# A change to a kernel

A Trainium2 kernel in raw Bass. Each change is traced through the code before it is run; then its result is given, and at the end why.

## The inputs

From the reference program:

~~~python
D_MODEL = 1024
BATCH = 1
SEQ = 1024
DEPTH = 2
N_EVEN = (DEPTH + 1) // 2
N_ODD = DEPTH // 2
MLA_HEADS = 8
MLA_NOPE = 64
MLA_ROPE = 32
MLA_V = 64
MLA_Q_RANK = 256
MLA_KV_RANK = 128
MLA_WIDTH = MLA_HEADS * MLA_V
ROPE_BASE = 10000.0
Q_BLOCK = 128
S5_WIDTH = 256
S5_GROUP = 16
S5_GROUPS = S5_WIDTH // S5_GROUP
S5_STATE = 64
DT_MIN = 1e-3
DT_MAX = 1e-1
GLA_HEADS = 4
GLA_KEY_WIDTH = D_MODEL // 2
GLA_WIDTH = D_MODEL
GLA_DK = GLA_KEY_WIDTH // GLA_HEADS
GLA_DV = GLA_WIDTH // GLA_HEADS
GLA_GATE_RANK = 16
GLA_GATE_NORM = 16.0
GLA_CHUNK = 64
EVEN_SPLITS = (MLA_Q_RANK, MLA_KV_RANK, MLA_ROPE, MLA_WIDTH, S5_WIDTH, S5_WIDTH)
EVEN_IN = sum(EVEN_SPLITS)
EVEN_MIX = MLA_WIDTH + S5_WIDTH
ODD_SPLITS = (GLA_KEY_WIDTH, GLA_KEY_WIDTH, GLA_WIDTH, GLA_GATE_RANK, GLA_WIDTH)
ODD_IN = sum(ODD_SPLITS)
ODD_MIX = GLA_WIDTH
DEEPNORM_ALPHA = (2 * DEPTH) ** 0.25
DEEPNORM_BETA = (8 * DEPTH) ** -0.25
LN_EPS = 1e-5
RMS_EPS = 1e-6
~~~

The reference program's inputs, by name, type and shape:

~~~text
x: float32 [1, 1024, 1024]
positions: int32 [1, 1024]
ln_g: float32 [2, 1024]
ln_b: float32 [2, 1024]
even_w_in: float32 [1, 1024, 1440]
mla_q_norm: float32 [1, 256]
mla_kv_norm: float32 [1, 128]
mla_w_uq: float32 [1, 256, 768]
mla_w_ukv: float32 [1, 128, 1024]
s5_a_re: float32 [1, 16, 64]
s5_a_im: float32 [1, 16, 64]
s5_log_dt: float32 [1, 16]
s5_b_re: float32 [1, 16, 64, 16]
s5_b_im: float32 [1, 16, 64, 16]
s5_c_re: float32 [1, 16, 16, 64]
s5_c_im: float32 [1, 16, 16, 64]
s5_d: float32 [1, 256]
s5_w_glu: float32 [1, 256, 256]
s5_b_glu: float32 [1, 256]
even_w_out: float32 [1, 768, 1024]
odd_w_in: float32 [1, 1024, 3088]
gla_w_gk2: float32 [1, 16, 512]
gla_b_gk: float32 [1, 512]
gla_g_norm: float32 [1, 256]
odd_w_out: float32 [1, 1024, 1024]
~~~

## The kernel

This version passes the check below. Parts that the changes do not touch are left out, as marked.

~~~python
import math
from collections import defaultdict
from contextlib import ExitStack
import concourse.bass as bass
from concourse import mybir
import numpy as np
F32 = mybir.dt.float32
BF16 = mybir.dt.bfloat16
F32R = mybir.dt.float32r
I32 = mybir.dt.int32
ALU = mybir.AluOpType
ACT = mybir.ActivationFunctionType
# ... lines 13 to 21 left out
class PsumPlan:
# ... lines 23 to 25 left out
    def give(self, job, *banks):
# ... lines 27 to 29 left out
        nth = self.counts[banks] = self.counts[banks] + 1
        before = {self.last_on[b] for b in banks if b in self.last_on}
        self.jobs[job] = (banks, nth, before)
# ... lines 33 to 63 left out
def hybrid_trunk(nc, x, x_cols, ln_g, ln_b, even_w_in, pos_cols, vec_cols, s5_rows, s5_skip, mla_w_uq,
# ... lines 65 to 68 left out
    H, NOPE, ROPE, VD = 8, 64, 32, 64
# ... lines 70 to 89 left out
    with ExitStack() as ctx:
# ... lines 91 to 316 left out
        x1_back = [sem(f"x1_back{s}") for s in range(4)]
        y_set, y_last_set = sem("y_set"), sem("y_last_set")
        y_stored = sem("y_stored")
        psum = ctx.enter_context(nc.psum_tensor("psum", [P, 8, 512], F32))
        x1_dram = nc.dram_tensor("x1_scratch", [S, D], F32, kind="Internal")
        u_dram = nc.dram_tensor("u_scratch", [W5, LC, NC5], F32, kind="Internal")
        u_chunks = u_dram.ap() if not isinstance(u_dram, bass.AP) else u_dram
        x1_rows = x1_dram.ap() if not isinstance(x1_dram, bass.AP) else x1_dram
        plan = PsumPlan(sem)
        turn, order = [0], list(range(8))
        def ring(*job):
            plan.give(job, order[turn[0] % 8])
            turn[0] += 1
        for i in range(NT):
            ring("gate0", i)
        for i in range(NT):
            ring("ina", i)
        for m in range(2):
            for n in range(2):
                ring("inu", m, n)
        for m in range(2):
            for n in range(2):
                ring("ings", m, n)
        def middle_steps():
            for i in range(NT):
                yield "cT", i
            for q in range(4):
                yield "MT", q
            for q in range(4):
                yield "K", q
            for q in range(4):
                yield "v", q
            for n in range(NT):
                yield "kp", n
                yield "vp", n
            yield "q", 0
            yield "q", 1
            for q in range(4):
                yield "y", q
            yield "qT", 0
            for n in range(4):
                yield "yT", n
            for n in range(4):
                yield "glu", n
            yield "qT", 1
            for n in range(4):
                yield "s", n
        for what, n in middle_steps():
            if what in ("kp", "vp"):
                others = [b for b in range(8) if b not in [plan.bank(("v", q)) for q in range(1, 4)]]
                at_turn = others[(2 * n + (what == "vp")) % len(others)]
                plan.give((what, n // 2, n % 2) if what == "kp" else (what, n), at_turn)
            elif what == "s":
                plan.give(("s", n), n)
            elif what == "glu":
                plan.give((what, n // 2, n % 2), 4 + n)
            elif what in ("q", "qT"):
                ring(what, n, 0)
                ring(what, n, 1)
            elif what == "yT":
                ring(what, n // 2, n % 2)
            else:
                ring(what, n)
        heads = [(2 * p + t, h) for p in range(NT // 2) for h in range(H) for t in range(2)]
        pt_jobs = {}
        count = 0
        for n, (i, h) in enumerate(heads):
            pt_jobs[i, h] = []
            for g in range(i // 4 + 1):
                pt_jobs[i, h].append((count, 4 * g, min(4, i + 1 - 4 * g)))
                count += 1
        STEPS = len(heads) // 2
        cell_of, cell_users = {}, []
        for m in range(STEPS):
            for g in range(heads[2 * m][0] // 4 + 1):
                cell_of[m, g] = len(cell_users)
                cell_users.append((m, g))
        SHORT = [n for n, (i, h) in enumerate(heads) if i < 4]
        def score_banks(n):
            return (n % 4,) if n in SHORT else (2 * (n % 2), 2 * (n % 2) + 1)
# ... lines 397 to 425 stand in the diff
            yield "ob", STEPS // 2 - 1
        for what, n in attention_steps():
            if what in ("q", "qT"):
                plan.give((what, *n), 6)
            elif what == "s":
                plan.give(("s", n), *score_banks(n))
            elif what == "pt":
                for number, _, _ in pt_jobs[heads[n]]:
                    plan.give(("pt", number), 4 + number % 2)
            elif what == "av" and n % 2 == 0:
                plan.give(("o", n // 2), 7)
            elif what == "ob":
                plan.give(("ob", n), 7)
            elif what == "z0":
                plan.give(("z0", 0, 0), 0)
                plan.give(("z0", 0, 1), 1)
            elif what == "gT":
                plan.give(("gT", n), 6)
        turn[0] = 2
        for i in range(NT):
            if i:
                ring("z0", i, 0)
                if i >= 2:
                    ring("x1T", i - 2, 1)
                ring("z0", i, 1)
                ring("x1T", i - 1, 0)
        ring("x1T", NT - 2, 1)
        def x1_halves(i):
            if i == NT:
                return [(NT - 1, 0), (NT - 1, 1)]
            return [(j, half) for j, half in ((i - 2, 1), (i - 1, 0)) if j >= 0] + ([(i - 1, 1)] if i == NT - 1 else [])
        plan.give(("gk", 0), 0)
        plan.give(("q1", 0), 1)
        plan.give(("k1", 0), 2)
        plan.give(("x1T", NT - 1, 0), 3)
        plan.give(("x1T", NT - 1, 1), 4)
        plan.give(("gk", 1), 5)
        for h in range(GH + 1):
            for m in range(2 * h, 2 * h + 2 if h < GH else 0):
                plan.give(("gate", m), 6 + m % 2)
            for m in range(max(1, 2 * h - 1), min(2 * h + 1, 2 * GH)):
                plan.give(("q1", m), (2 * m + 1) % 6)
                plan.give(("k1", m), (2 * m + 2) % 6)
        turn[0], order[:] = 0, [5, 0, 6, 7, 1, 2, 3, 4]
        A11, A12, S3, A22, S2, S1, S4 = range(7)
        ADDS_TO = (A12, A22, S1, S4)
        NVG = 56
        BLOCKS = {"A11": ((0, 0),), "A12": ((1, 0),), "S4": ((1, 1),),
                  "T3": ((1, 1), (0, 1)), "T2": ((0, 0),), "T4": ((1, 0),), "T1": ((1, 1),)}
        VG_LOADS = ([("A11", n) for n in range(4, 8)] + [("A12", n) for n in range(8, 16)]
                    + [("T3", n) for n in range(16, 20)]
                    + [pair for n in range(20, 24) for pair in (("T3", n), ("T2", n + 4))]
                    + [pair for n in range(24, 28) for pair in (("T4", n), ("T2", n + 4))]
                    + [("T4", n) for n in range(28, 32)] + [("T1", n) for n in range(40, 48)]
                    + [("S4", n) for n in range(48, 56)])
        VG_SUMS = [load for load in VG_LOADS if load[0][0] == "T"]
        for product in range(7):
            for name in ("v1", "g1"):
                for t in range(4):
                    if product in ADDS_TO:
                        plan.give((name, product, t), plan.bank((name, product - 1, t)))
                    else:
                        plan.give((name, product, t), order[(name == "g1") * 4 + t])
        def vg_slice(n):
            step_, k = divmod(n, 4)
            return step_ // 2, ("v1", "g1")[step_ % 2], k
        def vg_pieces(load):
            first = sum(len(BLOCKS[what]) for what, _ in VG_LOADS[:VG_LOADS.index(load)])
            return [first + j for j in range(len(BLOCKS[load[0]]))]
        def vg_landed(engine, load):
            for number in vg_pieces(load):
                engine.wait_ge(vg_loaded[number % 6], 16 * (number // 6 + 1))
        def vg_summed(engine, load):
            engine.wait_ge(vg_pool_sum, VG_SUMS.index(load) + 1)
        def vg_raw(n):
            product, name, k = vg_slice(n)
            if product in (S3, S2, S1):
                return block_sum[name, k][:, :]
            load = ({A11: "A11", A12: "A12", A22: "T4", S4: "S4"}[product], n)
            return vg_piece[vg_pieces(load)[0] % 6][:, :]
# ... lines 506 to 532 left out
        def gla_steps():
            yield "kT1", 0
            yield "at", 0
            for i in range(NT + LAG):
                if i + 1 < NT:
                    yield "kT1", i + 1
                    yield "at", i + 1
                if i < NT:
                    if i >= LAG:
                        yield "z1", i - LAG
                    if i >= LAG - 1:
                        yield "yT1", i - LAG + 1
                    if i + 1 < NT:
                        yield "ks", i
                    yield "o", i
                else:
                    if i - LAG + 1 < NT:
                        yield "yT1", i - LAG + 1
                    yield "z1", i - LAG
# ... lines 552 to 642 left out
        def _(sp):
# ... lines 644 to 728 left out
            plan.filled(sp, ("pt", pt_jobs[heads[-1]][-1][0]))
            for i in range(NT):
# ... lines 731 to 733 left out
                if i == 1:
                    plan.filled(sp, ("o", STEPS // 2 - 1))
                    wqk_load(0)
                    plan.drained(sp, ("ob", STEPS // 2 - 1))
# ... lines 738 to 772 left out
            for load in VG_LOADS:
                if load in (("T1", 44), ("S4", 51), ("S4", 55)):
                    q = (("T1", 44), ("S4", 51), ("S4", 55)).index(load)
# ... lines 776 to 937 left out
        def _(act):
# ... lines 939 to 973 left out
                 squares_done)
            for n in range(4):
                slice_hi("gs", n)
            for n in range(4, KD):
                slice_hi("u", n)
            for m in range(2):
                for n in range(2):
                    plan.filled(act, ("inu", m, n))
                    step.frees(act.activation(u_rows[:, m, :, n * NC5 // 2:(n + 1) * NC5 // 2],
                                              bank("inu", m, n).rearrange("p (c t) -> p t c", t=LC), ACT.Copy),
                               ("inu", m, n))
            for n in range(4, KD):
                slice_hi("gs", n)
            for m in range(2):
                for n in range(2):
                    plan.filled(act, ("ings", m, n))
                    step.frees(act.activation(gs5[:, m, n * 512:(n + 1) * 512], bank("ings", m, n), ACT.Silu),
                               ("ings", m, n))
            for q in range(4):
                plan.filled(act, ("K", q))
                step.frees(act.activation(Kt[:, 4 * q:4 * q + 4, :, :].rearrange("p g t h -> p (g t h)"),
                                          bank("K", q)[0:GS, :], ACT.Copy), ("K", q))
            act.wait_ge(s5_n2_set, 4)
            act.wait_ge(s5_d_added, 1)
            for i in range(NT):
                p, half = i // 2, i % 2
                plan.filled(act, ("kp", p, half))
                s = slice(half * 512, (half + 1) * 512)
                step(act.activation(kT[0:NOPE, 2 * p, s], bank("kp", p, half)[0:NOPE, :], ACT.Copy))
                step.frees(act.activation(kT[0:NOPE, 2 * p + 1, s], bank("kp", p, half)[NOPE:P, :], ACT.Copy),
                           ("kp", p, half))
                plan.filled(act, ("vp", i))
                pairs = bank("vp", i).rearrange("p (k s d) -> p k s d", k=H // 2, s=2)
                step(act.activation(V[i][:, :, 0:4:3, :], pairs, ACT.Copy))
                step.frees(act.activation(V_raw[i][:, :, 1:3, :], pairs, ACT.Copy), ("vp", i))
            def scaled_queries(n, half):
                plan.filled(act, ("q", n, half))
                step.frees(act.activation(qt[n % 2][:, 4 * half:4 * half + 4, :],
                                          bank("q", n, half)[:, 0:4 * QK].rearrange("p (h d) -> p h d", h=4),
                                          ACT.Copy, scale=SCALE), ("q", n, half))
            for n in range(2):
                scaled_queries(n, 0)
                scaled_queries(n, 1)
            for q in range(4):
                plan.filled(act, ("y", q))
                step.frees(act.activation(Y5[:, :, 4 * q:4 * q + 4, :],
                                          bank("y", q).rearrange("p (g t h) -> p t g h", g=4, t=LC),
                                          ACT.Gelu_apprx_tanh), ("y", q))
            y_turned(act, step, 0, 1)
            y_turned(act, step, 1, 1)
            act.wait_ge(small_loaded, 16 * 3)
            act.wait_ge(kpe_spread, 16 * H)
            act.wait_ge(s5_tt_set, 16 * LC)
            def exponentials(n):
                i, h = heads[n]
                src, place = scores(n)
                act.wait_ge(max_set, n + 1)
                before = n - (4 if n in SHORT else 2)
                if before >= 0:
                    plan.filled(act, ("pt", pt_jobs[heads[before]][-1][0]))
                step.frees(act.activation(prob[:, place:place + (i + 1) * P], src, ACT.Exp, bias=negmax[:, n % 4:n % 4 + 1],
                                          accum_out=rsum[:, i % 2, h:h + 1]), ("s", n))
            for k in range(4):
                job = ("glu", k // 2, k % 2)
                plan.filled(act, job)
                step.frees(act.activation(SGL[:, k, :], bank(*job), ACT.Sigmoid, bias=gla_c[:, 6 + k // 2:7 + k // 2]),
                           job)
            for n in range(4):
                exponentials(n)
            def mix_hi_tile(i):
                cols = slice(i * P, (i + 1) * P)
                plan.drained(act, ("ob", 4 * (i // 2) + 3))
                if i >= 2:
                    plan.filled(act, ("z0", i - 2, 1))
                step(act.activation(mix_hi[i % 2][:, 0:4, :], OT[:, :, cols], ACT.Copy))
                step(act.activation(mix_hi[i % 2][:, 4:6, :], gs5[:, :, cols], ACT.Copy), mix_hi_set)
            def output_parts(j):
                plan.filled(act, ("o", j))
                step.frees(act.activation(o_parts[:, :], bank("o", j), ACT.Copy), ("o", j))
            for what, n in attention_steps():
# ... lines 1054 to 1063 stand in the diff
                        plan.filled(act, ("pt", number))
                        cell = cell_of[n // 2, first // 4]
                        if n % 2 == 0 and cell >= 3:
# ... lines 1067 to 1074 stand in the diff
                    plan.filled(act, ("gT", n))
                    if n >= 2:
                        plan.drained(act, ("ob", n - 2))
                    step.frees(act.activation(gateT[n % 2][:, :], bank("gT", n)[:, 0:2 * P], ACT.Copy), ("gT", n))
            output_parts(STEPS // 2 - 1)
            def low_hi(n):
                s = slice(n * 512, (n + 1) * 512)
                plan.filled(act, ("gk", n))
                step(act.activation(low_parts[0:2 * GR, s], bank("gk", n)[0:2 * GR, :], ACT.Copy))
                step(act.activation(low_parts[4 * GR:6 * GR, s], bank("gk", n)[0:2 * GR, :], ACT.Copy), low_hi_set)
            for i in range(NT + 1):
                if i < NT:
                    act.wait_ge(var_set, i + 1)
                    step(act.activation(stat[:, 20:21], stat[:, 1:2], ACT.Sqrt, bias=eps[:, 0:1]), root_set)
                if i + 2 < NT:
                    mix_hi_tile(i + 2)
                if i == NT:
                    low_hi(0)
                for j, half in x1_halves(i):
                    plan.filled(act, ("x1T", j, half))
                    step(act.activation(x1T_hi[:, 4 * half:4 * half + 4, j * P:(j + 1) * P],
                                        bank("x1T", j, half).rearrange("p (k t) -> p k t", k=4), ACT.Copy),
                         x1_hi_set)
            low_hi(1)
            for h in range(GH + 1):
                if h < GH:
                    for n in range(2):
                        m = 2 * h + n
                        plan.filled(act, ("gate", m))
                        if h:
                            act.wait_ge(scanned, m - 1)
                        step.frees(act.activation(zb[:, n, :], bank("gate", m), ACT.Identity, bias=gla_c[:, h:h + 1]),
                                   ("gate", m))
                        step(act.activation(soft[:, n, :], zb[:, n, :], ACT.Abs))
                    step(act.activation(soft[:, :, :], soft[:, :, :], ACT.Exp, scale=-1.0))
                if h:
                    act.wait_ge(scanned, 2 * h)
                    if h >= 2:
                        act.wait_ge(qk_set, 2 * h - 2)
                    step(act.activation(dec[:, :, 0, :], cum[:, :, :], ACT.Exp, scale=1.0 / 16))
                    step(act.activation(dec[:, :, 1, :], cum[:, :, :], ACT.Exp, scale=-1.0 / 16), decay_set)
                if h < GH:
                    step(act.activation(soft[:, :, :], soft[:, :, :], ACT.Ln, bias=1.0), soft_set)
            for s in range(2):
                act.wait_ge(x1_stored[s], 16 * NT // 2)
            def vg_round(n):
                if n >= 7:
                    vg_done(act, n - 3)
                product = vg_slice(n)[0]
                if product in (A11, A12, S4):
                    vg_landed(act, ({A11: "A11", A12: "A12", S4: "S4"}[product], n))
                elif product == S2:
                    vg_summed(act, ("T2", n - 8))
                else:
                    vg_summed(act, ({S3: "T3", A22: "T4", S1: "T1"}[product], n))
                step(act.activation(vg_hi[n % 3][:, :], vg_raw(n), ACT.Copy), vg_hi_set)
            def rows_round(product, k):
                act.wait_ge(rows_summed, 4 * (S3, S2, S1, S4).index(product) + k + 1)
                if k == 0 and product in (S3, S2):
                    plan.filled(act, ("g1", A11 if product == S3 else S3, 3))
                step(act.activation(x1T_hi[rows_at(product, k)], row_raw(product, k), ACT.Copy), rows_hi_set)
            def product_out(name, product, t):
                job, dst = (name, product, t), {"v1": V1, "g1": SG}[name]
                above, below = ([dst[:, i, cols] for cols in (first_rows, last_rows)] for i in (t, 4 + t))
                out_ = ACT.Silu if name == "g1" else ACT.Copy
                if product == A11:
                    plan.filled(act, job)
                    step.frees(act.activation(above[1], bank(*job), ACT.Copy), job)
                elif product == A12:
                    plan.filled(act, job)
                    step.frees(act.activation(above[0], bank(*job), out_), job)
                elif name == "g1" and product in (S2, S1, S4):
                    plan.drained(act, job)
                    z = {S2: below[0], S1: below[1], S4: above[1]}[product]
                    step(act.activation(z, z, ACT.Silu))
            def w_out1_hi(q, j):
                act.wait_ge(w_out1_loaded, 16 * (q + 1))
                k, n = W1_PARTS[q][0] + j, W1_PARTS[q][1]
                cols = slice(n * 512, (n + 1) * 512)
                step(act.activation(w_out1[1][:, k, cols], w_out1[0][:, k, cols], ACT.Copy,
# ... lines 1155 to 1199 left out
        def _(vec):
# ... lines 1201 to 1386 left out
            for q in range(4):
                cos, sin = chunk_turns(q)
                w, v = (rot[:, j, :].rearrange("p (g c) -> p g c", g=4) for j in range(2))
                h = scans[q % 2]
                if q >= 2:
                    vec.wait_ge(s5_states_set, q - 1)
                plan.filled(vec, ("v", q))
                step(vec.tensor_tensor(w, bank("v", q).rearrange("p (g c) -> p g c", g=4), cos, ALU.mult))
                src = bank("v", q).rearrange("p (g c) -> p g c", g=4)
                step(vec.tensor_tensor(v[0:NS], src[NS:P], sin[NS:P], ALU.mult))
                step.frees(vec.tensor_tensor(v[NS:P], src[0:NS], sin[0:NS], ALU.mult), ("v", q))
                serial(vec.scalar_tensor_tensor(rot[:, 0, :], rot[:, 1, :], sign[:, 0:1], rot[:, 0, :],
                                                ALU.mult, ALU.add))
                for j in range(4):
                    step(vec.tensor_tensor_scan(h[:, j, :], mag8[:, 4 * q + j:4 * q + j + 1].to_broadcast([P, NC5]),
                                                w[:, j, :], 0.0, ALU.mult, ALU.add), s5_scanned if j == 3 else None)
            def queries_turned(n, half):
                plan.filled(vec, ("qT", n, half))
                step.frees(vec.tensor_copy(qTt[:, n % 2, 4 * half:4 * half + 4, :],
                                           bank("qT", n, half)[0:QK, :].rearrange("p (h t) -> p h t", h=4)),
                           ("qT", n, half))
            def score_max(n):
                plan.filled(vec, ("s", n))
                step(vec.tensor_reduce(negmax[:, n % 4:n % 4 + 1], scores(n)[0], AX_X, ALU.max, negate=True), max_set)
            step(vec.tensor_copy(shift[:, 0:VD], ident[:, VD:2 * VD]))
            step(vec.tensor_copy(shift[:, 2 * VD:3 * VD], ident[:, 0:VD]))
            step(vec.tensor_tensor(shift[:, VD:2 * VD], ident[:, 0:VD], ident[:, 0:VD], ALU.subtract))
            vec.wait_ge(kpe_spread, 16 * H)
            vec.wait_ge(s5_tt_set, 16 * LC)
            queries_turned(0, 0)
            queries_turned(0, 1)
            y_turned(vec, step, 0, 0)
            y_turned(vec, step, 1, 0)
            for k in range(4):
                plan.drained(vec, ("yT", k // 2, k % 2))
            for k in range(4):
                m, n = k // 2, k % 2
                s = slice(n * 512, (n + 1) * 512)
                step(vec.tensor_tensor(gs5[:, m, s], gs5[:, m, s], YT[:, m, s], ALU.mult))
            queries_turned(1, 0)
            queries_turned(1, 1)
            for n in range(4):
                score_max(n)
            for k in range(4):
                m, n = k // 2, k % 2
                s = slice(n * 512, (n + 1) * 512)
                plan.drained(vec, ("glu", m, n))
                step(vec.tensor_tensor(gs5[:, m, s], gs5[:, m, s], SGL[:, k, :], ALU.mult), s5_out_set)
            def gate_scaled(j):
                p, k = divmod(j, 4)
                plan.drained(vec, ("s", 4 * j + 3))
                sums, inverses = (t[:, :, 2 * k:2 * k + 2] for t in (rsum, rinv))
                step(vec.reciprocal(inverses, sums))
                block_ = gate[:, k, 2 * p * P:2 * (p + 1) * P].rearrange("p (t h d) -> p t h d", t=2, h=2)
                step(vec.tensor_tensor(block_, block_, inverses.unsqueeze(3).to_broadcast([P, 2, 2, VD]), ALU.mult),
                     gated)
            def output_gated(j):
                p, k = divmod(j, 4)
                plan.filled(vec, ("ob", j))
                plan.drained(vec, ("gT", j))
                cols = slice(2 * p * P, 2 * (p + 1) * P)
                src = bank("ob", j)
                step(vec.tensor_tensor(OT[0:VD, k, cols], src[0:VD, 0:2 * P], gateT[j % 2][0:VD, :], ALU.mult))
                step.frees(vec.tensor_tensor(OT[VD:P, k, cols], src[VD:P, 2 * P:4 * P], gateT[j % 2][VD:P, :],
                                             ALU.mult), ("ob", j))
            def mix_lo_tile(i):
                cols = slice(i * P, (i + 1) * P)
                vec.wait_ge(mix_hi_set, i + 1)
                step(vec.tensor_tensor(OT_lo[:, :, cols], OT[:, :, cols], mix_hi[i % 2][:, 0:4, :].bitcast(F32),
                                       ALU.subtract))
                step(vec.tensor_tensor(gs5_lo[:, :, cols], gs5[:, :, cols], mix_hi[i % 2][:, 4:6, :].bitcast(F32),
                                       ALU.subtract), mix_split)
            def low_lo(n):
                s = slice(n * 512, (n + 1) * 512)
                vec.wait_ge(low_hi_set, n + 1)
                step.frees(vec.tensor_tensor(low_parts[2 * GR:4 * GR, s], bank("gk", n)[0:2 * GR, :],
                                             low_parts[0:2 * GR, s].bitcast(F32), ALU.subtract), ("gk", n))
            for what, n in attention_steps():
                if what == "qT":
                    queries_turned(*n)
# ... lines 1467 to 1480 stand in the diff
            output_gated(STEPS // 2 - 1)
            for i in range(NT + 1):
                if i == NT:
                    low_lo(0)
                if i < NT:
                    vec.wait_ge(xres_loaded[i % 2], 16 * (i // 2 + 1))
                    if i >= 2:
                        vec.wait_ge(x1_stored[i % 2], 16 * (i // 2))
                    layer_norm(zn[:, i % 2, :], x_res[:, i % 2, :], "z0", i, i)
                if i + 2 < NT:
                    mix_lo_tile(i + 2)
                for j, half in x1_halves(i):
                    vec.wait_ge(x1_hi_set, 2 * j + half + 1)
                    at_ = (slice(None), slice(4 * half, 4 * half + 4), slice(j * P, (j + 1) * P))
                    step.frees(vec.tensor_tensor(x1T_lo[at_], bank("x1T", j, half).rearrange("p (k t) -> p k t", k=4),
                                                 x1T_hi[at_].bitcast(F32), ALU.subtract), ("x1T", j, half))
            low_lo(1)
            step(vec.memset(resets[:, :], 1.0))
            step.settle()
            serial(vec.memset(resets[:, :].rearrange("p (c t) -> p c t", t=GC)[:, :, 0:1], 0.0))
            for h in range(GH + 1):
                for n in range(2 if h else 0):
                    m = 2 * h - 2 + n
                    s = slice(n * 512, (n + 1) * 512)
                    vec.wait_ge(decay_set, h)
                    plan.filled(vec, ("q1", m))
                    step.frees(vec.scalar_tensor_tensor(QD[:, h - 1, s], bank("q1", m), GDK ** -0.5, dec[:, n, 0, :],
                                                        ALU.mult, ALU.mult), ("q1", m))
                    plan.filled(vec, ("k1", m))
                    step.frees(vec.tensor_tensor(KI[:, h - 1, s], bank("k1", m), dec[:, n, 1, :], ALU.mult),
                               ("k1", m))
                    step(vec.tensor_copy(ends[:, h - 1, 8 * n:8 * n + 8],
                                         dec[:, n, 0, :].rearrange("p (c t) -> p c t", t=GC)[:, :, GC - 1]), qk_set)
                for n in range(2 if h < GH else 0):
                    vec.wait_ge(soft_set, h + 1)
                    z = zb[:, n, :]
                    serial(vec.scalar_tensor_tensor(z, z, 0.0, soft[:, n, :], ALU.min, ALU.subtract))
                    step(vec.tensor_tensor_scan(cum[:, n, :], resets[:, :], z, 0.0, ALU.mult, ALU.add), scanned)
            step(vec.tensor_tensor(two_ends[:, :, 1:NT], ends[:, :, 1:NCH - 1:2], ends[:, :, 2:NCH:2], ALU.mult),
                 two_ends_set)
            def w_out1_lo(q, j):
                vec.wait_ge(w_out1_hi_set, 4 * q + j + 1)
                k, n = W1_PARTS[q][0] + j, W1_PARTS[q][1]
                cols = slice(n * 512, (n + 1) * 512)
                step(vec.scalar_tensor_tensor(w_out1[2][:, k, cols], w_out1[0][:, k, cols], gla_c[:, 4 + k % 2:5 + k % 2],
                                              w_out1[1][:, k, cols].bitcast(F32), ALU.mult, ALU.subtract), w_out1_split)
            def vg_low(n):
                vec.wait_ge(vg_hi_set, n - 3)
                step(vec.tensor_tensor(vg_lo[n % 3][:, :], vg_raw(n), vg_hi[n % 3][:, :].bitcast(F32), ALU.subtract),
                     vg_split)
            def rows_low(product, k):
                vec.wait_ge(rows_hi_set, 4 * ROW_SUMS.index(product) + k + 1)
                at_ = rows_at(product, k)
                step(vec.tensor_tensor(x1T_lo[at_], row_raw(product, k), x1T_hi[at_].bitcast(F32), ALU.subtract), rows_split)
            def rows_sum(product, k):
                def parts(block_):
                    return (x_[rows_at(block_, k)].bitcast(F32) for x_ in (x1T_hi, x1T_lo))
                if product == S3:
                    (a_hi, a_lo), (b_hi, b_lo), raw, low = parts(A11), parts(A21), s3_raw[:, k, :], s2_raw[:, k, :]
                    step(vec.tensor_tensor(raw, a_hi, b_hi, ALU.subtract))
                    step(vec.tensor_tensor(low, a_lo, b_lo, ALU.subtract))
                    step(vec.tensor_tensor(raw, raw, low, ALU.add), rows_summed)
                elif product == S2:
                    (a_hi, a_lo), raw = parts(A22), s2_raw[:, k, :]
                    step(vec.tensor_tensor(raw, a_hi, s3_raw[:, k, :], ALU.subtract))
                    step(vec.tensor_tensor(raw, raw, a_lo, ALU.add), rows_summed)
                elif product == S1:
                    (a_hi, a_lo), (b_hi, b_lo) = parts(A21), parts(A22)
                    hi, lo = x1_hi_raw[rows_at(S1, k)], x1_lo_raw[rows_at(S1, k)]
                    step(vec.tensor_tensor(hi, a_hi, b_hi, ALU.add))
                    step(vec.tensor_tensor(lo, a_lo, b_lo, ALU.add))
                    step(vec.tensor_tensor(lo, lo, hi, ALU.add), rows_summed)
                else:
                    (a_hi, a_lo), hi, lo = parts(A12), x1_hi_raw[rows_at(S4, k)], x1_lo_raw[rows_at(S4, k)]
                    step(vec.tensor_tensor(hi, a_hi, s2_raw[:, k, :], ALU.subtract))
                    step(vec.tensor_tensor(lo, hi, a_lo, ALU.add), rows_summed)
            def product_sum(name, product, t):
                job, dst = (name, product, t), {"v1": V1, "g1": SG}[name]
                if product in (A11, A12):
                    return
# ... lines 1561 to 1642 left out
        def _(pe):
# ... lines 1644 to 1682 left out
            def gate_tiles(c, k, w):
                for i in range(NT):
                    if i % 4 == 0:
                        pe.wait_ge(xT_split, 2 * k + i // 4 + 1)
                    yield ("gate0", i), 0, 512, True, ([x_[:, i * P:(i + 1) * P] for x_ in x_parts(k)], w)
# ... lines 1688 to 1700 left out
            def queries_turn(n, half):
                pe.wait_ge(q_turned, n + 1)
                turned(("qT", n, half), [(qt[n % 2][:, h, :], QK) for h in range(4 * half, 4 * half + 4)])
            def score(n):
                i, h = heads[n]
                if h % 4 == 0:
                    plan.drained(pe, ("qT", i, h // 4))
# ... lines 1708 to 1719 left out
            for what, n in middle_steps():
# ... lines 1721 to 1763 left out
                elif what == "qT":
# ... lines 1765 to 1815 left out
            for what, n in attention_steps():
# ... lines 1817 to 1821 left out
                elif what == "qT":
# ... lines 1823 to 1825 left out
                elif what == "pt":
                    plan.drained(pe, ("s", n))
                    for number, first, blocks in pt_jobs[heads[n]]:
# ... lines 1829 to 1831 left out
                elif what == "av":
# ... lines 1833 to 1838 left out
                    for k in range(2 * p + 2):
                        if k % 4 == 0:
                            for key in heads[2 * n:2 * n + 2]:
                                plan.drained(pe, ("pt", pt_jobs[key][k // 4][0]))
# ... lines 1843 to 1851 left out
                elif what == "ob":
                    plan.claim(pe, ("ob", n))
                    pe.matmul(bank("ob", n)[0:VD, 0:2 * P], shift[:, 0:VD], o_parts[:, 0:2 * P],
                              start=False, stop=True, skip_group_check=True)
                    pe.matmul(bank("ob", n)[:, 2 * P:4 * P], shift[:, VD:3 * VD], o_parts[:, 2 * P:4 * P],
                              start=False, stop=True, skip_group_check=True).then_inc(plan.full(("ob", n)), 1)
                elif what == "gT":
                    p, k = divmod(n, 4)
                    pe.wait_ge(gated, n + 1)
                    turned(("gT", n), [(gate[:, k, i * P:(i + 1) * P], P) for i in (2 * p, 2 * p + 1)])
# ... lines 1862 to 1904 left out
            def values_gates(n):
# ... lines 1906 to 1912 left out
                if product in ROW_SUMS:
                    pe.wait_ge(rows_split, 4 * ROW_SUMS.index(product) + k + 1)
# ... lines 1915 to 2016 left out
~~~

## The check

Each version is built for the chip and then run in the instruction-level simulator with its race detector on. The run must end, and the outputs must be finite and agree with the reference within bounds. A version can fail by a data race, a semaphore race, a deadlock, NaN or inf, wrong values, a read of memory that it has not written, or a refusal by the build. The simulator fills memory that was never written with NaN and refuses most reads of bytes that still belong to an earlier tile. The race detector takes semaphore waits and drains, with what follows from them, as order. Queue order serves between TensorE's matmuls and transposes, except in the row-tile case below; on another engine it does not order a compute instruction's write after an earlier compute instruction's read, whatever the distance. It also counts as data races, when nothing orders them, two engines on one PSUM bank and 32-partition quadrant, reads included; two matmuls from different row tiles of one tiling mode into one bank and quadrant; and two Pool instructions in which different Q7 cores both read or both write the same 16 partitions, the cores being counted from each operand's start partition. A wait on an engine's compute instruction covers its earlier compute instructions. Most reads of SBUF or PSUM bytes last written under another tensor's name are refused, padding included.

## Change 1, to the kernel above

~~~diff
--- before.py
+++ after.py
@@ -397,29 +397,38 @@
         def scores(n):
             i, b0, w = heads[n][0], score_banks(n)[0], (heads[n][0] + 1) * P
             return psum[:, b0:b0 + len(score_banks(n)), :].rearrange("p a b -> p (a b)")[:, 0:w], b0 * 512
-        OUTPUT_TURNS = [4 * j + (6 if 4 * j + 5 in SHORT else 4) for j in range(STEPS // 2 - 1)]
+        OUTPUT_TURNS = [4 * j + (6 if 4 * j + 3 in SHORT else 4) for j in range(STEPS // 2 - 1)]
         def values_turn(n):
-            return n > 2 and n % 2 == int(n in SHORT)
+            if n % 4 == 1 and n - 2 in SHORT:
+                return (n - 5) // 2, (n - 3) // 2
+            if n % 2 == 0 and n - 2 not in SHORT:
+                return (n - 2) // 2,
+            return ()
+        def queries_at(p, r):
+            places = (3, 4, 5, 7) if p else (0, 1, 3, 4)
+            if p < 3 and r in places:
+                return (2 * p + 2 + places.index(r) // 2, places.index(r) % 2),
+            return ()
         def attention_steps():
             for n, (i, h) in enumerate(heads):
                 p, r = divmod(n, 16)
-                if values_turn(n):
-                    yield "av", (n - 2) // 2
+                for m in values_turn(n):
+                    if m >= 0:
+                        yield "av", m
                 yield "pt", n
-                if n in OUTPUT_TURNS:
-                    yield "gT", OUTPUT_TURNS.index(n)
-                    yield "ob", OUTPUT_TURNS.index(n)
-                if p and r in (1, 2):
-                    yield "qT", (2 * p + r - 1, 1)
-                if p < 3 and r in (10, 11):
-                    yield "qT", (2 * p + r - 8, 0)
-                if p < 3 and r in ((3, 5, 6, 7) if p else (0, 1, 2, 3)):
-                    nth = ((3, 5, 6, 7) if p else (0, 1, 2, 3)).index(r)
-                    yield "q", (2 * p + 2 + nth // 2, nth % 2)
+                if p and r in (0, 1):
+                    yield "qT", (2 * p + r, 1)
+                if p < 3 and r in (9, 11):
+                    yield "qT", (2 * p + 2 + (r == 11), 0)
+                for key in queries_at(p, r):
+                    yield "q", key
                 if n + 4 in SHORT:
                     yield "s", n + 4
                 if n + 2 < len(heads) and n + 2 not in SHORT:
                     yield "s", n + 2
+                if n in OUTPUT_TURNS:
+                    yield "gT", OUTPUT_TURNS.index(n)
+                    yield "ob", OUTPUT_TURNS.index(n)
             yield "av", STEPS - 1
             yield "gT", STEPS // 2 - 1
             yield "z0", 0
@@ -1054,10 +1063,8 @@
                 if what == "q":
                     scaled_queries(*n)
                 elif what == "pt":
-                    if n % 2 == 0 and n >= 4:
+                    if n % 2 == 0 and n + 1 not in SHORT:
                         exponentials(n + 1)
-                    if n in OUTPUT_TURNS:
-                        output_parts(OUTPUT_TURNS.index(n))
                     if n == 2:
                         act.wait_ge(s5_out_set, 4)
                     for number, first, blocks in pt_jobs[heads[n]]:
@@ -1067,8 +1074,12 @@
                             values_done(act, *cell_users[cell - 3])
                         (hi, _), source = prob_blocks(n, number, first, blocks)
                         step(act.activation(hi, source, ACT.Copy), prob_hi_set)
-                    if n % 2 and 4 <= n + 1 < len(heads):
+                    if 4 <= n + 3 and n + 3 in SHORT:
+                        exponentials(n + 3)
+                    if n % 2 and n + 1 < len(heads) and n + 1 not in SHORT:
                         exponentials(n + 1)
+                    if n in OUTPUT_TURNS:
+                        output_parts(OUTPUT_TURNS.index(n))
                     if n in (58, 60):
                         mix_hi_tile((n - 58) // 2)
                 elif what == "gT":
@@ -1467,14 +1478,18 @@
                 elif what == "s":
                     score_max(n)
                 elif what == "pt":
-                    if n in OUTPUT_TURNS:
+                    if n in OUTPUT_TURNS and n not in SHORT:
                         gate_scaled(OUTPUT_TURNS.index(n))
-                    if n - 1 in OUTPUT_TURNS:
+                    if n - 1 in OUTPUT_TURNS and n - 1 not in SHORT:
                         output_gated(OUTPUT_TURNS.index(n - 1))
                     for number, first, blocks in pt_jobs[heads[n]]:
                         vec.wait_ge(prob_hi_set, number + 1)
                         (hi, lo), source = prob_blocks(n, number, first, blocks)
                         step.frees(vec.tensor_tensor(lo, source, hi.bitcast(F32), ALU.subtract), ("pt", number))
+                    if n + 1 in OUTPUT_TURNS and n + 1 in SHORT:
+                        gate_scaled(OUTPUT_TURNS.index(n + 1))
+                    if n - 1 in OUTPUT_TURNS and n - 1 in SHORT:
+                        output_gated(OUTPUT_TURNS.index(n - 1))
                     if n in (59, 61):
                         mix_lo_tile((n - 59) // 2)
             gate_scaled(STEPS // 2 - 1)
~~~

### Trace

1. The hunks, in order.
 - Hunk 1a: `OUTPUT_TURNS` tests `4 * j + 3` instead of `4 * j + 5`. This decides when `gT` (bank 6) and `ob` (bank 7) are issued.
 - Hunk 1b: `values_turn` returns a tuple, so short heads get their `av` steps in pairs (bank 7, job `o`).
 - Hunk 1c: `queries_at` and the `qT` turns move (bank 6, `qt`, `qTt`).
 - Hunk 1d: `gT` and `ob` are now yielded after the `s` steps.
 - Hunk 2 (act): `exponentials(n + 1)` at even n is limited to long heads.
 - Hunk 3 (act): short heads use `exponentials(n + 3)` after the copies, and `output_parts` moves behind them.
 - Hunk 4 (vec): `gate_scaled` and `output_gated` move for short turns.

2. Constants. `heads` runs p, h, t, so n = 16p + 2h + t and i = 2p + t. With NT = 8 there are 64 heads and STEPS = 32. `SHORT` holds i < 4, which is n = 0..31. Short scores use bank n % 4; long ones use banks 0,1 or 2,3.

3. Exponentials. The prologue does 0..3. At n = 1, n + 3 = 4 runs, and this goes on to n = 28 with 31. At n = 29 and 30, n + 3 is 32 and 33, not in SHORT. At n = 31 the odd branch runs 32, and at n = 32 the even branch runs 33. Each head is done once, in the order that `max_set` counts. Does `exponentials(4)` ask for something too late? It needs `score_max(4)`, from `s` 4 yielded at turn 0, and pt 0 filled. Both precede, so this closes.

4. `negmax[:, n % 4]`. `score_max(4)` writes column 0, which exponential 0 reads. `s` 4 takes bank 0, last held by `s` 0, which that exponential frees. The claim that follows `give`'s `before` set covers it. `s` 34 takes banks 0,1 after `s` 32, and column 2 was last read by exponential 30, whose drain `s` 33 (banks 2,3) needed. Ordered.

5. Queries. For p = 0, `q` comes at turns 0, 1, 3, 4, `qT` (2,0) at 9 and (3,0) at 11. `s` 16 is yielded at turn 12 and `s` 17 at 13, both later. `qT` (2,1) and (3,1) come at 16 and 17, and `s` 24 at 20. For p = 1, `qT` (4,0) comes at 25 and `s` 32 at 30. `qT` (2,1) overwrites heads 4..7 of i = 0, whose last score, n = 14, was yielded at turn 10. `q` (4,0) at 19 refills `qt[0]` after `qT` (2,1) at 16. No inversion here.

6. Cells. Short m has cell m. At n = 6 act waits on the values of m = 0 (`av` at turn 5), at n = 8 on m = 1 (turn 5), at n = 10 on m = 2 (turn 9). At n = 32, cells 16 and 17 need m = 13 (turn 29) and m = 14 (turn 33). Is turn 33 too late? TensorE's pt 32 uses job numbers 32 and 33, whose banks need only pt numbers 30 and 31 drained. TensorE therefore reaches turn 33 and issues `av` 14 while act waits. The wait is late but satisfiable.

7. Values. `values_turn(5)` = (0, 1), `values_turn(9)` = (2, 3), and so on to `values_turn(33)`, where n - 2 = 31 is in SHORT: (14, 15). Then `values_turn(34)`: 34 is even and 32 is not in SHORT, so it gives (16,). After that 36 gives 17, up to 62 giving 30, with 31 at the end. `n = 0` gives -1, dropped by `if m >= 0`. Every m occurs once.

8. Output turns. j = 0..7 satisfy 4j + 3 < 32, so the turns are 6, 10, ..., 30, 34. From j = 8 they are 36, 40, ..., 60. The earlier code put j = 7 at 32, since 4j + 5 = 33 was outside SHORT, and `av` 16 came at turn 34.

9. Bank 7 sequence, from `plan.give(("o", n // 2), 7)` at even `av` and `plan.give(("ob", n), 7)`.
 - First trips: `o` 0 at turn 5, `ob` 0 at 6, `o` 1 at 9, `ob` 1 at 10.
 - Middle: `o` 6 at 29, `ob` 6 at 30, `o` 7 at 33.
 - Turn 34: the values loop comes first, so `av` 16 gives `o` 8. Then come `pt` 34 and `s` 36, and only then `gT` 7 and `ob` 7.
 The order is `o` 7, `o` 8, `ob` 7, where all other j keep `o` j directly followed by `ob` j. At turn 36, `av` 17 precedes `ob` 8, which suits j = 8 by itself.

10. Does that order block? `before = {self.last_on[b] ...}` for `ob` 7 is now {`o` 8}. TensorE issues `plan.claim(pe, ("ob", n))` ahead of the `ob` matmuls. The body of `claim` is left out, but it is the only wait shown between act's read of `o` and the `ob` matmuls, so it must wait for the earlier holder's drain. `o` 8 is freed by `output_parts(8)`, which first does `plan.filled(act, ("o", 8))`. `o` 8 is full only after `av` 17, at turn 36. TensorE would be waiting at turn 34 for something its own later instruction enables.

11. An earlier block on the same path: `o` 8 has before = {`o` 7}, freed by `output_parts(7)`. Act calls that at `pt` 34, after `plan.filled(act, ("pt", number))` for pt 34. TensorE issues pt 34 after `av` 16. If the unprinted start of the `av` branch claims `o` 8, TensorE waits for `o` 7's drain, act waits for pt 34, and pt 34 sits behind TensorE's wait. This closes a cycle already at `av` 16, and step 10 closes another even if that claim is missing.

12. Could anything free `o` 7 earlier on act? At turn 33 act does the pt 33 copies and `exponentials(34)`; 33 is not in `OUTPUT_TURNS`. At `pt` 34, `exponentials(35)` comes first, then the pt wait, then `output_parts(7)`. Nothing earlier. Vector also stops in `pt` 34 on `prob_hi_set`, so it cannot help.

13. Vector moves. Short turn 6: `gate_scaled(0)` at the end of `pt` 5 waits for `s` 3 drained, done in the prologue. `output_gated(0)` at the end of `pt` 7 needs `ob` 0 and gT 0, both yielded at turn 6. Turn 34 is not in SHORT, so `gate_scaled(7)` opens `pt` 34 and `output_gated(7)` opens `pt` 35. No fault before turn 34.

14. `o_parts`: `output_parts(j)` waits for `o` j full, which follows `ob` j - 1 on TensorE for j up to 7. The Trainium skill's TensorE page says matmuls start and complete in program order, so the old contents are read before the overwrite. This holds up to the jam.

15. Forecast: the handover from short to long heads puts `o` 8 on bank 7 ahead of `ob` 7. The resulting wait cycle is met on every schedule, and the printed first and middle trips show no earlier race. The run should stop around turn 34 with TensorE, ScalarE and VectorE all waiting. Wrong sums from the overwritten `o` 7 would need the claims to be absent, which ranks far behind.

Verdict before the run: it deadlocks (chance of passing: 4 in 100).

### Result

The version deadlocked.

~~~text
DeadlockException: Deadlock detected!
simulate(): machine quiescent with 6 timeline(s) still parked — deadlock:
  Core 0: ACT waits for PE, PE waits for ACT.
  Core 0: ACT is stuck at I-2026 (EventSemaphore, just before kernel.py:1076): bank4_full (Sem243) is 29 and must be >= 30. PE I-7575 (Matmult, kernel.py:1668) would add 1, but comes 18 instructions after I-7555, where PE is stuck; 53 more instructions would add to it.
  Core 0: PE is stuck at I-7555 (EventSemaphore, just before kernel.py:1860): bank7_free (Sem250) is 25 and must be >= 26. ACT I-2034 (Activation, kernel.py:1061) would add 1, but comes 5 instructions after I-2026, where ACT is stuck; 41 more instructions would add to it.
  Core 0: DVE is stuck at I-4329 (TensorTensor, kernel.py:1488): prob_hi_set (Sem143) is 36 and must be >= 37. ACT I-2027 (Activation, kernel.py:1076) would add 1, but comes 1 instruction after I-2026, where ACT is stuck; 59 more instructions would add to it.
  Core 0: PL is stuck at I-869 (EventSemaphore, just before kernel.py:601): bank6_free (Sem248) is 34 and must be >= 36. ACT I-2038 (Activation, kernel.py:1089) would add 1, but comes 7 instructions after I-2026, where ACT is stuck; 40 more instructions would add to it.
  Core 0: SP is stuck at I-423 (DMACopy, kernel.py:721): bank6_full (Sem247) is 34 and must be >= 40. PE I-7585 (Matmult, kernel.py:1668) would add 1, but comes 25 instructions after I-7555, where PE is stuck; 40 more instructions would add to it.
~~~

## Trying a fix

Step 11 found this. TensorE, at bank7_free 25 of 26, waits for output_parts(7), line 1061; ScalarE, at bank4_full 29 of 30, waits for pt job 36, behind av 16. Output turn 7 must precede av 16 at turn 34, which job 37's cell needs.

~~~diff
--- before.py
+++ after.py
@@ -398,5 +398,6 @@
             i, b0, w = heads[n][0], score_banks(n)[0], (heads[n][0] + 1) * P
             return psum[:, b0:b0 + len(score_banks(n)), :].rearrange("p a b -> p (a b)")[:, 0:w], b0 * 512
-        OUTPUT_TURNS = [4 * j + (6 if 4 * j + 3 in SHORT else 4) for j in range(STEPS // 2 - 1)]
+        OUTPUT_TURNS = [4 * j + (6 if 4 * j + 6 in SHORT else 5 if 4 * j + 3 in SHORT else 4)
+                        for j in range(STEPS // 2 - 1)]
         def values_turn(n):
             if n % 4 == 1 and n - 2 in SHORT:
~~~

Only j = 7 moves, from turn 34 to 33. Bank 7 then goes o 7, ob 7, o 8; bank 6 keeps qT (5, 1), gT 7, q (6, 0). ScalarE drains o 7 after the pt 33 copies, and VectorE opens pt 33 with gate_scaled(7) and pt 34 with output_gated(7), before av 16 is needed. The new same-turn gT and ob close no cycle by the printed waits. A race in the long phase that the jam hid is the main remaining risk. Chance of passing: 87 in 100.

The patched version passed the check.

The pass confirms that turn 33 clears the jam, and no race showed behind it; the patched version was not run on a chip. The patch cures the fault: bank 7 now runs `o` 7, `ob` 7, `o` 8. It gives up the turn that the other short heads keep between `av` and output, since `av` 14 and 15, `gT` 7 and `ob` 7 share turn 33. No other printed place needs mending.

## Why change 1 failed

The rule, read from the code and the message: a wait never ends if the increment that it needs can come only after that same wait, be it later in the same queue or behind another engine's wait that depends on it. Before the change, `4 * j + 5 in SHORT` put j = 7 at turn 32, so `output_parts(7)` and `ob` 7 came ahead of `av` 16. A chip would hang too, as the debugging-hangs page of the Trainium skill lists unsatisfiable semaphore waits as a cause of hangs.

The trace in hindsight. The forecast was right. Step 11 decided it, and step 9 supplied the order `o` 7, `o` 8, `ob` 7.

One clause of step 9 is false: it says that all other j keep `o` j directly followed by `ob` j. For j = 8 the order is `o` 8, `ob` 7, `ob` 8, so `ob` 7 stands between them. Step 10 itself uses the right order, and the forecast does not depend on that clause.

Step 10 rested on the unprinted body of `claim`, and step 11 on the unprinted start of the `av` branch. The message settles the latter: the release of bank 7 is awaited before the matmul of `pt` 34. It also bears out step 6: the copies of jobs 0 to 35 were done, so the late values wait at turn 32 was met.

Step 10's second cycle, at `ob` 7, was never reached. The patched version lacks it, because `ob` 7 comes at turn 33 and `o` 8 at turn 34.

To carry over. When a schedule changes the turns of several steps that share one PSUM bank, list the bank's holders across the switch between two regimes (here short to long heads), and check that each release comes, in its own engine's queue, before any wait that depends on the next claim.
